# A change to a kernel

A Trainium2 kernel in raw Bass. Each change is traced through the code before it is run; then its result is given, and at the end why.

## The inputs

From the reference program:

~~~python
D_MODEL = 1024
BATCH = 1
SEQ = 1024
DEPTH = 1
DEC_BATCH = 8
DEC_SEQ = 1
PAST_LEN = 8192
PAGE_SIZE = 128
MIX_WIDTH = D_MODEL
A_WIDTH = 3 * MIX_WIDTH // 8
A_HEADS = 4
A_HEAD_DIM = A_WIDTH // A_HEADS
CHUNK = 128
B_WIDTH = 3 * MIX_WIDTH // 8
B_BLOCKS = 8
B_BLOCK_DIM = B_WIDTH // B_BLOCKS
CONV_WIDTH = 4
LRU_C = 8.0
C_WIDTH = MIX_WIDTH - A_WIDTH - B_WIDTH
C_HEADS = 4
C_HEAD_DIM = C_WIDTH // C_HEADS
N_MEM = 256
IN_WIDTH = 3 * A_WIDTH + 2 * B_WIDTH + 2 * C_WIDTH
EPS = 1e-6
kernel_name = "hymba_gmlp_rglru_memxattn_step"
_drawn_inputs = setup_inputs
def setup_inputs(seed: int = 0) -> dict:
    key = jax.random.key(seed)
    ks = jax.random.split(key, 32)
    f32 = jnp.float32
    nrm = lambda k, s, sc: jax.random.normal(k, s, f32) * sc
    a_init = jax.random.uniform(ks[20], (DEPTH, B_WIDTH), f32, 0.9, 0.999)
    return {
        "x_prompt": nrm(ks[0], (BATCH, SEQ, D_MODEL), 1.0),
        "x_sample": nrm(ks[1], (DEC_BATCH, DEC_SEQ, D_MODEL), 1.0),
        "mem_prompt": nrm(ks[2], (BATCH, N_MEM, D_MODEL), 1.0),
        "cache_mem_k": nrm(ks[3], (DEPTH, DEC_BATCH, N_MEM, C_HEADS, C_HEAD_DIM), 1.0),
        "cache_mem_v": nrm(ks[4], (DEPTH, DEC_BATCH, N_MEM, C_HEADS, C_HEAD_DIM), 1.0),
        "state_conv": nrm(ks[5], (DEPTH, DEC_BATCH, CONV_WIDTH - 1, B_WIDTH), 1.0),
        "state_h": nrm(ks[6], (DEPTH, DEC_BATCH, B_WIDTH), 0.5),
        "g_pre": 1.0 + nrm(ks[7], (DEPTH, D_MODEL), 0.02),
        "g_post": 1.0 + nrm(ks[8], (DEPTH, D_MODEL), 0.02),
        "w_in": nrm(ks[9], (DEPTH, D_MODEL, IN_WIDTH), D_MODEL ** -0.5),
        "w_out": nrm(ks[10], (DEPTH, MIX_WIDTH, D_MODEL), MIX_WIDTH ** -0.5),
        "g_v": 1.0 + nrm(ks[11], (DEPTH, A_WIDTH), 0.02),
        "w_s": nrm(ks[12], (DEPTH, A_HEADS, CHUNK, CHUNK), CHUNK ** -0.5),
        "b_s": 1.0 + nrm(ks[13], (DEPTH, A_HEADS, CHUNK), 0.02),
        "w_conv": nrm(ks[14], (DEPTH, CONV_WIDTH, B_WIDTH), CONV_WIDTH ** -0.5),
        "b_conv": nrm(ks[15], (DEPTH, B_WIDTH), 0.01),
        "w_a": nrm(ks[16], (DEPTH, B_BLOCKS, B_BLOCK_DIM, B_BLOCK_DIM), B_BLOCK_DIM ** -0.5),
        "b_a": nrm(ks[17], (DEPTH, B_WIDTH), 0.01),
        "w_x": nrm(ks[18], (DEPTH, B_BLOCKS, B_BLOCK_DIM, B_BLOCK_DIM), B_BLOCK_DIM ** -0.5),
        "b_x": nrm(ks[19], (DEPTH, B_WIDTH), 0.01),
        "lru_lambda": jnp.log(a_init) - jnp.log1p(-a_init),
        "g_mem": 1.0 + nrm(ks[21], (DEPTH, D_MODEL), 0.02),
        "w_mk": nrm(ks[22], (DEPTH, D_MODEL, C_WIDTH), D_MODEL ** -0.5),
        "w_mv": nrm(ks[23], (DEPTH, D_MODEL, C_WIDTH), D_MODEL ** -0.5),
    }
def setup_inputs(seed=0):
    import zlib
    import numpy as np
    out = dict(_drawn_inputs(seed))
    spreads = {}
    factors = {'g_post': 38.735,
     'g_v': 25.641,
     'b_s': 45.084,
     'b_a': 22.797,
     'b_x': 8.0,
     'g_mem': 20.508,
     'cache_mem_k': 3.904,
     'cache_mem_v': 3.118}
    for name, (base, spread) in spreads.items():
        noise = np.random.default_rng([zlib.crc32(name.encode()), seed]).standard_normal(out[name].shape)
        drawn = base * np.exp(spread * noise) if base else spread * noise
        out[name] = __import__('jax').numpy.asarray(drawn.astype(out[name].dtype))
    for name, factor in factors.items():
        out[name] = (out[name] * factor).astype(out[name].dtype)
    return out
~~~

## The kernel

This version passes the check below. Parts that the changes do not touch are left out, as marked.

~~~python
from contextlib import ExitStack
import numpy as np
import concourse.bass as bass
from concourse import mybir
F = mybir.dt.float32
R = mybir.dt.float32r
ALU = mybir.AluOpType
ACT = mybir.ActivationFunctionType
AX = mybir.AxisListType
P = 128
DM = 1024
NT, NS = 1024, 8
TT = NT + NS
KT = DM // P
NG = 3
GN = TT // NG
NCH = NT // P
LASTC = TT - P
WF = 2 * P
NL = 32
EPS = 1e-6
NM, MT = 256, 2
NH, HD = 4, 64
AH, AD = 4, 96
AW = AH * AD
# ... lines 26 to 39 left out
GD, GS = 3 * P, 5 * 32
GW = GD + GS + P
class Tally:
    def __init__(self, eng, sem):
        self.eng, self.sem, self.base, self.k = eng, sem, 0, 0
# ... lines 45 to 47 left out
    def wait(self):
        self.eng.wait_ge(self.sem, self.base + self.k)
# ... lines 50 to 52 left out
def build(nc, d):
    with ExitStack() as ctx:
        def sb(name, shape, dt=F):
            return ctx.enter_context(nc.sbuf_tensor(name, shape, dt))
        def sem(name):
            return ctx.enter_context(nc.semaphore(name))
        x_hi, x_lo = sb("x_hi", [P, KT, TT], R), sb("x_lo", [P, KT, TT], R)
        w_stage = sb("w_stage", [P, 2, DM])
        w_hi, w_lo = sb("w_hi", [P, 2, DM], R), sb("w_lo", [P, 2, DM], R)
        rstdB = sb("rstdB", [P, TT])
        probs = sb("probs", [P, TT])
        with nc.sbuf_tensor("kv", [P, TT], F) as kvf:
# ... lines 65 to 76 stand in the diff
        ones = kvf[:, 4 * P:5 * P]
        p_s = sb("p_s", [32, NM])[:, :]
        par = sb("par", [P, N_PAR])
        ssq, rstd = sb("ssq", [P, MT]), sb("rstd", [P, MT])
        ssv, rstdv = sb("ssv", [P, 36]), sb("rstdv", [P, 36])
        negm = sb("negm", [P, 4])
        sums, rsum = sb("sums", [P, 4]), sb("rsum", [P, 4])
# ... lines 84 to 88 left out
        ps = ctx.enter_context(nc.psum_tensor("ps", [P, 8, 512], F))
        with nc.sbuf_tensor("mixT", [P, KT, TT], F) as mixT, \
             nc.sbuf_tensor("zT", [P, 11, TT], F) as zT, \
             nc.sbuf_tensor("x_ring", [P, 2, TT], F) as x_ring, \
             nc.sbuf_tensor("probsT", [P, TT], F) as probsT:
# ... lines 94 to 122 left out
        zf = zT[:, :, :].rearrange("p a b -> p (a b)")
        memT = zf[:, 2 * TT:2 * TT + KT * NM].rearrange("p (k m) -> p k m", k=KT)
        w_mem = zf[:, 4 * TT:4 * TT + KT * 512].rearrange("p (k m) -> p k m", k=KT)
        mem_nat = zf[:, 8 * TT:8 * TT + MT * DM].rearrange("p (k m) -> p k m", k=MT)
# ... lines 127 to 150 stand in the diff
        def wo_source(n):
            if n in (0, 1, 7):
                return w_stage[:, n % 7, :]
            return wo_early[:, n - 2, :] if n < 6 else zT[:, 0, 0:DM]
        def pc(name, i=0, n=1):
            return par[:, PAR[name] + i:PAR[name] + i + n]
        par_in, rows_in, gatew_in, wsT_in, memn_in = map(sem, (
            "par_in", "rows_in", "gatew_in", "wsT_in", "memn_in"))
        memT_in = [sem(f"memT_in{i}") for i in range(4)]
        wm_in = [sem(f"wm_in{i}") for i in range(4)]
# ... lines 161 to 169 stand in the diff
            "kv_stored", "conv_stored", "h_stored", "vs_stored", "ys_stored"))
        const_set, w_masked, wlo_done, qc_done, xsq_done, whi_done, xhi_done = map(sem, (
            "const_set", "w_masked", "wlo_done", "qc_done", "xsq_done", "whi_done", "xhi_done"))
        xlo_done, memg_done, root_done, xsum_done, rstdB_done = map(sem, (
            "xlo_done", "memg_done", "root_done", "xsum_done", "rstdB_done"))
        kvp_done, kv_done, kTp_done, khi_done, klo_done, vhi_done, vlo_done = map(sem, (
            "kvp_done", "kv_done", "kTp_done", "khi_done", "klo_done", "vhi_done", "vlo_done"))
        mhi_done, mlo_done, wmlo_done = map(sem, ("mhi_done", "mlo_done", "wmlo_done"))
# ... lines 178 to 181 left out
        z_done, z_used, rstdp_done = map(sem, ("z_done", "z_used", "rstdp_done"))
        gcsig_done = sem("gcsig_done")
        sc_done, negm_done, p_done, pTp_done, pThi_done, pTlo_done = map(sem, (
            "sc_done", "negm_done", "p_done", "pTp_done", "pThi_done", "pTlo_done"))
        rsum_done, pn_done, pv_done, fix_done, c_done = map(sem, (
            "rsum_done", "pn_done", "pv_done", "fix_done", "c_done"))
        lam_done, elam_done, nsp_done, conv_done = map(sem, ("lam_done", "elam_done", "nsp_done", "conv_done"))
        gate_done, gate_used, vt_done, vt_used = map(sem, ("gate_done", "gate_used", "vt_done", "vt_used"))
# ... lines 190 to 192 left out
        y_half, ysq_half, yg_half, y_last, x_free = map(sem, ("y_half", "ysq_half", "yg_half", "y_last", "x_free"))
        (oshi_done, os_done, ys_done, yslo_done, ysum_done, yssq_done, ysroot_done, ys_ready,
         xs_in) = map(sem, (
            "oshi_done", "os_done", "ys_done", "yslo_done", "ysum_done", "yssq_done",
            "ysroot_done", "ys_ready", "xs_in"))
        vsq_done, vsum_done, vroot_done, vr_done, vn_done = map(sem, (
            "vsq_done", "vsum_done", "vroot_done", "vr_done", "vn_done"))
        gasig_done, ga_done, gar_done = map(sem, ("gasig_done", "ga_done", "gar_done"))
        sp_done, mix_done, mT_done, a_done = map(sem, ("sp_done", "mix_done", "mT_done", "a_done"))
# ... lines 202 to 210 stand in the diff
            "y_done", "ysq_done", "yms_done", "yroot_done", "y_used", "y_ready"))
        dve_own, act_own = sem("dve_own"), sem("act_own")
        block = ctx.enter_context(nc.Block())
        @block.sync
        def _(sp):
# ... lines 216 to 228 stand in the diff
                    sp.dma_start(w_stage[:, k - 2, WF:DM], d["w_tiles"][k - 2, :, WF:DM]).then_inc(w_in[k - 2], 16)
                sp.dma_start(mixT[:, k, :], d["xT"][:, k, :]).then_inc(ktile_in[k], 16)
            sp.wait_ge(wlo_done, 1)
            load_w(2, 0)
            for i in range(4):
                kk = slice(2 * i, 2 * i + 2)
# ... lines 235 to 237 left out
            sp.wait_ge(wlo_done, 2)
            load_w(3, 1)
            sp.dma_start(rows[:, :], d["rows"].partition_broadcast(P)).then_inc(rows_in, 16)
            sp.dma_start(wsT[:, :, :], d["wsT"]).then_inc(wsT_in, 16)
            sp.dma_start(gate_w[:, :, :], d["gate_w"]).then_inc(gatew_in, 16)
            for u in range(2):
                sp.wait_ge(wlo_done, 3 + u)
                load_w(4 + u, u)
# ... lines 246 to 257 stand in the diff
                    load_w(i * 2 + (6 + u), u)
            for j in range(3):
                sp.wait_ge(z_used, 3 * (T_XB + j + 1))
                sp.dma_start(d["o_conv"][:, j, :], zT[:, 2 + j, NT - 3:TT]).then_inc(conv_stored, 16)
            sp.dma_start(d["o_st"], pc("st_conv", 0, 72)).then_inc(h_stored, 16)
            for m in (12, 13, 14, 15):
                sp.wait_ge(wlo_done, m - 1)
                load_w(m, m % 2)
            sp.wait_ge(wlo_done, 15)
            load_w(16, 0)
            sp.wait_ge(vn_done, 3)
            sp.dma_start(d["o_vs"], v_tok[P - NS:P, 8, :]).then_inc(vs_stored, 16)
            sp.wait_ge(wlo_done, 16)
            load_w(17, 1)
# ... lines 272 to 278 stand in the diff
            def load_wo(n):
                sp.dma_start(wo_source(n), d["w_out"][K_ORDER[n]]).then_inc(ktile_in[n], 16)
            for n in range(4, 6):
# ... lines 282 to 294 stand in the diff
            sp.dma_start(d["o_h"], h_last[:, :, :]).then_inc(h_stored, 16)
            def load_x(c0, slot):
                sp.dma_start(x_ring[:, slot, 0:DM], d["x_all"][bass.ds(c0, P), :]).then_inc(x_in[slot], 16)
# ... lines 298 to 301 left out
            sp.wait_ge(cache_read, 2 * NS)
# ... lines 303 to 305 left out
            with sp.Fori(0, 3) as i:
                for v in range(2):
                    u = 1 - v
                    sp.wait_ge(y_ready, i * 2 + (v + 1))
                    sp.dma_start(d["o_y"][bass.ds(i * (2 * P) + v * P, P), :], y_out[:, u, :]).then_inc(y_stored[u], 16)
# ... lines 311 to 327 left out
        def _(pe):
            def parts(g, slot, k, cols, x, bank):
                wk = slice(k * P, (k + 1) * P)
                for n, (w, xx) in enumerate(((w_hi, x_hi), (w_hi, x_lo), (w_lo, x_hi))):
                    last = pe.matmul(ps[:, bank, 0:GN], w[:, slot, wk], xx[:, k, cols],
                                     start=(x == 0 and n == 0), stop=(x == KT - 1 and n == 2))
                return last
            def gemm(m, g, slot, between=None):
# ... lines 336 to 339 left out
                for x, k in enumerate(K_ORDER if last_use else range(KT)):
                    last = parts(g, slot, k, slice(g * GN, (g + 1) * GN), x, g)
# ... lines 342 to 358 left out
            def start_tiles(m, k):
# ... lines 360 to 363 left out
                for g in range(NG):
                    if m == 0 and k in (1, 2):
                        pe.wait_ge(xglo_done, k * NG + g + 1)
                    last = parts(g, m, k, slice(g * GN, (g + 1) * GN), k, 3 * m + g)
# ... lines 368 to 388 left out
            for k in range(KT):
                pe.wait_ge(mlo_done, k // 2 + 1)
                pe.wait_ge(wmlo_done, k // 2 + 1)
                for mt in range(MT):
                    for n, (a, w) in enumerate(((memT_hi, w_mem_hi), (memT_lo, w_mem_hi),
                                                (memT_hi, w_mem_lo))):
                        last = pe.matmul(ps[:, 3 + mt, :], a[:, k, mt * P:(mt + 1) * P], w[:, k, :],
# ... lines 396 to 400 left out
            for t in range(2):
                for mt in range(MT):
                    last = pe.transpose(ps[:, 5, t * NM + mt * P:t * NM + (mt + 1) * P],
# ... lines 404 to 411 left out
            def values():
                for h in range(NH):
                    even = h % 2 == 0
                    main, low = (slice(HD, 3 * HD), slice(0, 2 * HD))[::1 if even else -1]
                    out = ps[:, 6 + h // 2, (h % 2) * 256:(h % 2 + 1) * 256]
                    for mt in range(MT):
                        x = 2 * h + mt
                        pe.matmul(out, v_z[mt][:, h, main], pT_hi[h // 2][:, x % 4, :],
                                  start=(mt == 0), stop=False, skip_group_check=True)
                        last = pe.matmul(out, v_z[mt][:, h, low], pT_lows[:, x, :],
                                         start=False, stop=(mt == 1), skip_group_check=True)
                last.then_inc(pv_done, 1)
            def sample_scores(n):
                if n == 0:
                    pe.wait_ge(qb_done, 4)
# ... lines 427 to 435 stand in the diff
                for u in range(2):
                    m, s = i * 2 + (ATT0 + u), i * 2 + u
                    pe.wait_ge(qc_done, s * 2 + 2)
                    for t in range(2):
                        for hh in range(2):
                            out = ps[:, 3 + hh, t * NM:(t + 1) * NM]
                            pe.matmul(out, q_st[:, u, hh, t, :], k_hh[:, hh, t, :], start=True, stop=False)
                            last = pe.matmul(out, q_st[:, u, hh, t, :], k_ll[:, hh, t, :], start=False, stop=True)
                            if t == 1:
                                last.then_inc(sc_done, 1)
# ... lines 446 to 453 left out
                    for b in range(2):
                        pe.wait_ge(pn_done, s * 4 + (2 + 2 * b))
                        for n in range(4):
                            last = pe.transpose(ps[:, 5 + b, n * P:(n + 1) * P],
# ... lines 458 to 471 left out
            def gates(j, g):
                pe.wait_ge(glo_done, (3, 6, 8)[j])
                for gate in range(2):
# ... lines 475 to 479 left out
                    at = (GD + 32, GD + GS, GD)[j]
# ... lines 481 to 484 left out
                    if j == 1:
                        pe.matmul(out, gw_hi[:, gate, next_w], strips[j][:, cols], start=False, stop=False)
                        last = pe.matmul(out, gw_lo[:, gate, next_w], strips[j][:, cols], start=False, stop=True)
                    else:
                        rows_in_use = slice(0, 96 if j == 0 else P)
                        last = pe.matmul(out, gw_hi[rows_in_use, gate, next_w], strips[j][rows_in_use, cols],
# ... lines 491 to 496 left out
            def v_transpose(c):
# ... lines 498 to 501 left out
                for j in range(3):
                    last = pe.transpose(ps[:, 6 + c % 2, j * P:(j + 1) * P],
                                        zT[:, 5 + j, col0(c):col0(c) + P], ident[:, :])
                last.then_inc(vt_done, 1)
            for g in range(NG):
                gemm(12, g, 0)
                v_transpose(3 * g)
                v_transpose(3 * g + 1)
# ... lines 510 to 522 stand in the diff
            def spatial(c):
                pe.wait_ge(vn_done, c // 4 + 1)
                pe.wait_ge(vt_used if c < 2 else mix_done, 9 if c < 2 else c - 1)
                for h in range(AH):
                    last = pe.matmul(ps[:, 6 + c % 2, h * AD:(h + 1) * AD], wsT[:, h, :],
                                     v_tok[:, c, h * AD:(h + 1) * AD], start=True, stop=True)
                last.then_inc(sp_done, 1)
# ... lines 530 to 536 left out
            for g in range(NG):
                gemm(15 + (g + 1) // 3, (g + 1) % 3, 1 - (g + 1) // 3)
                if g == 1:
                    pe.wait_ge(sp_norm, 1)
                    pe.wait_ge(gate_used, 12)
                    for mt in range(MT):
                        last = pe.matmul(ps[:, 5, mt * 32:(mt + 1) * 32], p_s[:, mt * P:(mt + 1) * P],
                                         ident[0:32, 0:32], start=True, stop=True)
                    last.then_inc(s3_done, 1)
                for c in range(3 * g, 3 * g + 3):
                    pe.wait_ge(mix_done, 9)
# ... lines 548 to 550 left out
                        pe.wait_ge(gate_used, 12)
                    for j in range(3):
# ... lines 553 to 569 stand in the diff
                    if first:
                        pe.wait_ge(wo_done, x + 1)
                    for n in range(2):
                        last = product(u, k, n, x)
                last.then_inc(y_done, 1)
            def product(u, k, n, x):
                ok, cols = slice(k * P, (k + 1) * P), slice(n * 512, (n + 1) * 512)
                for part, (o, w) in enumerate(((o_hi, wo_hi), (o_hi, wo_lo), (o_lo, wo_hi))):
                    last = pe.matmul(ps[:, 3 * u + n, :], o[:, u, ok], w[:, k, cols],
# ... lines 579 to 583 left out
            for x, k in enumerate(K_ORDER):
                for n in range(2):
# ... lines 586 to 588 left out
                    last = pe.matmul(ps[0:NL, 6 + n, :], o_s[:, k, 0:NL], wo_lo[:, k, cols],
# ... lines 590 to 597 left out
            for n in range(2):
                for x, k in enumerate(K_ORDER):
                    last = product(0, k, n, x)
                last.then_inc(y_half, 1)
        @block.scalar
        def _(act):
# ... lines 604 to 664 left out
            for mt in range(MT):
                act.activation(v_z[mt][:, :, HD:2 * HD], kv[:, mt, 256:512].rearrange("p (h n) -> p h n", h=NH),
                               ACT.Copy).then_inc(vhi_done, 1)
            def split_q(c0, slot):
                for hh in range(2):
                    r = slice(hh * HD, (hh + 1) * HD)
                    act.activation(q_st[r, slot, hh, :, :], zT[r, 0:2, bass.ds(c0, P)], ACT.Copy).then_inc(qhi_done, 1)
# ... lines 672 to 674 left out
            for src in range(2):
                for hh in range(2):
                    r, to = slice(hh * HD, (hh + 1) * HD), (hh + src) % 2
                    act.activation(k_hh[to * HD:(to + 1) * HD, hh, :, :],
                                   ps[r, 5, :].rearrange("p (t n) -> p t n", t=2), ACT.Copy,
                                   scale=-HD ** -0.5).then_inc(khi_done, 1)
            act.wait_ge(const_set, 10)
# ... lines 682 to 694 stand in the diff
                act.wait_ge(kv_stored, 16)
                act.wait_ge(pv_done, pair + 1)
                act.activation(fix[0:HD, :, :], ps[HD:P, 6:8, 0:256], ACT.Copy).then_inc(fix_done, 1)
                act.activation(fix[HD:P, :, :], ps[0:HD, 6:8, 256:512], ACT.Copy).then_inc(fix_done, 1)
            def attention(s, u, after=None, samples=()):
                for h in range(NH):
# ... lines 701 to 708 left out
                for h in range(NH):
                    act.activation(probs[:, h * NM:(h + 1) * NM], probs[:, h * NM:(h + 1) * NM], ACT.Copy,
                                   scale=rsum[:, h:h + 1]).then_inc(pn_done, 1)
# ... lines 712 to 718 stand in the diff
                                   ps[:, 5 + b, :].rearrange("p (x q) -> p x q", x=4), ACT.Copy).then_inc(pThi_done, 1)
# ... lines 720 to 726 stand in the diff
                    corrections(i)
                attention(i * 2 + (v + 1), 1 - v, i * (2 * P) + (v + 2) * P, samples)
            two_more(0, 0, (6, 7))
            act.wait_ge(cache_read, NS)
            act.activation(p_s, ps[32:64, 7, 0:NM], ACT.Copy).then_inc(s1c_done, 1)
            act.wait_ge(snegm_done, 1)
            act.activation(p_s, p_s, ACT.Exp, bias=sst[:, 1:2], scale=HD ** -0.5,
                           accum_out=sst[:, 2:3]).then_inc(sp_exp, 1)
# ... lines 735 to 739 left out
            act.activation(gw_hi[:, :, :], gate_w[:, :, :], ACT.Copy).then_inc(ghi_done, 1)
# ... lines 741 to 759 left out
            def decay(j):
                act.wait_ge(gate_used, 6 * (j + 1))
                act.wait_ge(placed, 2 * j)
                act.activation(s_th, s_rs[j], ACT.Tanh, scale=nsp[:, j:j + 1]).then_inc(decay_done, 1)
                act.activation(s_a2, s_rs[j], ACT.Exp, scale=lt[:, 5, j:j + 1]).then_inc(decay_done, 1)
                act.wait_ge(decay_done, 3 * j + 2)
                act.activation(s_rs[j], s_rs[j], ACT.Exp, scale=nsp[:, j:j + 1]).then_inc(decay_done, 1)
# ... lines 767 to 772 left out
            def root_b(j):
                act.wait_ge(rest_done, j + 1)
                act.activation(s_th, s_th, ACT.Sqrt, scale=-1.0).then_inc(root_b_done, 1)
# ... lines 776 to 806 left out
            root_b(0)
            gate_sigmoids(1, 0)
            gate_sigmoids(1, 1)
# ... lines 810 to 821 stand in the diff
                act.wait_ge(z_used, 3 * (T_GB + g + 1))
# ... lines 823 to 833 stand in the diff
            def y_stats(c, u):
# ... lines 835 to 837 left out
                act.activation(probs[:, 0:DM].rearrange("p (a b) -> p a b", a=2), ps[:, 3 * u:3 * u + 2, :],
# ... lines 839 to 884 left out
        def _(pool):
# ... lines 886 to 926 left out
            pool.affine_select(out=wsT[:, :, :], in_=wsT[:, :, :], compare_op=ALU.is_ge, fill=0.0, base=0,
                               pattern=[[0, AH], [1, P]], channel_multiplier=-1).then_inc(w_masked, 1)
# ... lines 929 to 941 left out
            pool.wait_ge(scan_done, 2)
# ... lines 943 to 948 stand in the diff
            def low_o(c0, slot):
                pool.tensor_tensor(o_lo[:, slot, :].rearrange("p (k n) -> p k n", k=KT),
                                   mixT[:, :, bass.ds(c0, P)],
                                   o_hi[:, slot, :].bitcast(F).rearrange("p (k n) -> p k n", k=KT),
                                   ALU.subtract).then_inc(o_done, 1)
            def add_x(c, u, arrived):
                pool.wait_ge(y_used, c + 2)
                pool.wait_ge(x_in[u], arrived)
                pool.tensor_tensor(y_out[:, u, :], y_out[:, u, :], x_ring[:, u, 0:DM], ALU.add).then_inc(y_ready, 1)
# ... lines 958 to 960 left out
            pool.tensor_tensor(o_s[:, :, NL:2 * NL], mixT[:, :, TT - NL:TT], o_s[:, :, 0:NL].bitcast(F),
                               ALU.subtract).then_inc(os_done, 1)
# ... lines 963 to 971 left out
        def _(dve):
# ... lines 973 to 979 left out
            def grp(g):
                return slice(g * GN, (g + 1) * GN)
# ... lines 982 to 1043 left out
            for hh in range(2):
                r = slice(hh * HD, (hh + 1) * HD)
                for to in range(2):
                    dve.scalar_tensor_tensor(k_ll[to * HD:(to + 1) * HD, hh, :, :],
                                             ps[r, 5, :].rearrange("p (t n) -> p t n", t=2), -HD ** -0.5,
                                             k_hh[r, hh, :, :].bitcast(F), ALU.mult, ALU.subtract).then_inc(klo_done, 1)
            def gate_c(j):
                dve.wait_ge(gcsig_done, j + 1)
                dve.tensor_tensor(mixT[:, 6 + j, :], mixT[:, 6 + j, :], sig_c[j], ALU.mult)
            for g in range(NG):
                evac(3, g, mixT[:, 7, grp(g)])
            dve.wait_ge(q_done, 2)
            for t in range(2):
                for hh in range(2):
# ... lines 1058 to 1069 stand in the diff
                dve.wait_ge(s2_done, 1)
                own.link(dve.tensor_reduce(sst[:, 0:1], p_s, AX.X, ALU.max))
                dve.tensor_scalar(sst[:, 1:2], sst[:, 0:1], -HD ** -0.5, None, ALU.mult).then_inc(snegm_done, 1)
            def sample_norm():
                dve.wait_ge(sp_exp, 1)
                own.link(dve.reciprocal(sst[:, 3:4], sst[:, 2:3]))
                dve.tensor_scalar(p_s, p_s, sst[:, 3:4], None, ALU.mult).then_inc(sp_norm, 1)
            def attended(pair):
                dve.wait_ge(fix_done, 2 * pair + 2)
                own.mark(dve.tensor_tensor(fix[0:HD, :, :], ps[0:HD, 6:8, 0:256], fix[0:HD, :, :], ALU.add))
                dve.tensor_tensor(fix[HD:P, :, :], ps[HD:P, 6:8, 256:512], fix[HD:P, :, :], ALU.add).then_inc(pv_read, 1)
# ... lines 1081 to 1086 left out
            def attend(m, s, dst, between=(None,) * 3, samples=()):
                u = s % 2
                for hh in range(2):
                    dve.wait_ge(sc_done, s * 2 + (hh + 1))
                    dve.tensor_reduce(negm[:, 2 * hh:2 * hh + 2],
                                      ps[:, 3 + hh, :].rearrange("p (t n) -> p t n", t=2), AX.X,
# ... lines 1093 to 1099 stand in the diff
                    between[0]()
                evac(m, 0, dst(0))
                if between[1]:
                    between[1]()
                evac(m, 1, dst(1))
                for b in range(2):
                    dve.wait_ge(pThi_done, s * 2 + (b + 1))
                    dve.tensor_tensor(pT_lows[:, 4 * b:4 * b + 4, u * P:(u + 1) * P],
                                      ps[:, 5 + b, :].rearrange("p (x q) -> p x q", x=4),
                                      pT_hi[b][:, :, u * P:(u + 1) * P].bitcast(F), ALU.subtract).then_inc(pTlo_done, 1)
                if between[2]:
                    between[2]()
                evac(m, 2, dst(2))
            def convolve(j):
# ... lines 1114 to 1127 left out
                def third():
                    own.wait()
# ... lines 1130 to 1137 stand in the diff
                attend(m, m - ATT0, lambda g: zT[:, m - 2, grp(g)], convolve(m - 7))
            def decay_rates():
                dve.wait_ge(elam_done, 1)
                own.link(dve.tensor_scalar(lt[:, 3, :], lt[:, 1, :], 2.0, None, ALU.add))
# ... lines 1142 to 1178 left out
            def rest(j):
                dve.wait_ge(decay_done, 3 * (j + 1))
                dve.scalar_tensor_tensor(s_th, s_a2, 1.0, s_th, ALU.add, ALU.mult).then_inc(rest_done, 1)
            def scan(j):
                dve.wait_ge(root_b_done, j + 1)
                dve.wait_ge(ixc_done, j + 1)
                r, i = s_rs[j], s_is[j]
                own.link(dve.tensor_tensor(i, i, s_th, ALU.mult))
                dve.tensor_tensor_scan(s_th[:, 0:NT], r[:, 0:NT], i[:, 0:NT], 0.0, ALU.mult, ALU.add).then_inc(scan_done, 1)
                own.link(dve.tensor_tensor(s_th[:, NT:TT], r[:, NT:TT], pc("st_h", 8 * j, 8), ALU.mult))
                dve.tensor_tensor(s_th[:, NT:TT], s_th[:, NT:TT], i[:, NT:TT], ALU.add).then_inc(scan_done, 1)
# ... lines 1190 to 1210 left out
            def mixed(c):
                vc = v_tok[:, c, :].rearrange("p (h n) -> p h n", h=AH)
# ... lines 1213 to 1215 left out
            def mixed_samples():
                vc = v_tok[:, NCH, :].rearrange("p (h n) -> p h n", h=AH)
# ... lines 1218 to 1250 left out
            def times_a(c):
                dve.wait_ge(mT_done, c + 1)
                n, a = (P, 0) if c < NCH else (NS, P - NS)
                dve.tensor_tensor(mixT[:, 0:3, c * P:c * P + n],
                                  ps[:, MIX_BANKS[c % 3], 0:AW].rearrange("p (j n) -> p j n", j=3)[:, :, a:a + n],
                                  mixT[:, 0:3, c * P:c * P + n], ALU.mult).then_inc(a_done, 1)
            dve.wait_ge(gar_done, 3)
            dve.wait_ge(gate_done, 12)
            evac(15, 0, zT[:, 10, grp(0)])
# ... lines 1260 to 1275 stand in the diff
                dve.tensor_tensor(out, ps[:, g, 0:GN], out, ALU.mult).then_inc(z_used, 1)
            dve.wait_ge(a_done, 9)
            def close_b(j):
                dve.wait_ge(placed, 2 * (j + 1))
                dve.wait_ge(gbm_done, j + 1)
                dve.tensor_tensor(mixT[:, 3 + j, :], mixT[:, 3 + j, :], zT[:, 8 + j, :], ALU.mult).then_inc(b_done, 1)
            for g in range(NG):
# ... lines 1283 to 1295 stand in the diff
                dve.wait_ge(wohi_done, n + 1)
                dve.tensor_tensor(wo_lo[:, k, 0:DM], wo_source(n), wo_hi[:, k, 0:DM].bitcast(F),
                                  ALU.subtract).then_inc(wo_done, 1)
            times_u(18, 0)
            times_u(18, 1)
# ... lines 1301 to 1311 stand in the diff
                low_wo(n)
# ... lines 1313 to 1323 left out
            dve.tensor_tensor(y_s, ps[0:NL, 6:8, :], probsT[0:NL, 0:DM].rearrange("p (a b) -> p a b", a=2),
                              ALU.add).then_inc(ysum_done, 1)
# ... lines 1326 to 1333 left out
            base = own.base + own.k
# ... lines 1335 to 1382 left out
        for at, width, out, rows in ((GD, 32, 256, ((32, 224), (64, 224), (96, 224))),
                                     (GD + GS - 32, 32, 96, ((0, 128), (32, 128), (64, 128))),
                                     (GD + GS, P, 128, ((0, 256), (32, 256), (64, 96), (96, 96)))):
# ... lines 1386 to 1417 left out
    hh = r["o_h"].transpose(1, 0, 2).reshape(AW, 1 + NS)
# ... lines 1419 to 1423 left out
~~~

## The check

Each version is built for the chip and then run in the instruction-level simulator with its race detector on. The run must end, and the outputs must be finite and agree with the reference within bounds. A version can fail by a data race, a semaphore race, a deadlock, NaN or inf, wrong values, a read of memory that it has not written, or a refusal by the build. The simulator fills memory that was never written with NaN and refuses most reads of bytes that still belong to an earlier tile.

## Change 1, to the kernel above

~~~diff
--- before.py
+++ after.py
@@ -65,12 +65,13 @@
             pass
         s_r1 = sb("s_r1", [P, TT], R)
         kv = kvf[:, 0:MT * 512].rearrange("p (m n) -> p m n", m=MT)
-        small_T = sb("small_T", [P, 64])
-        rows = sb("rows", [P, AW + 8])
+        fold = sb("fold", [64, 32])
         with nc.sbuf_tensor("gate_w", [P, 2, GW], F) as gate_w:
             pass
         gw_lo, gw_hi = sb("gw_lo", [P, 2, GW], R), sb("gw_hi", [P, 2, GW], R)
-        wsT = sb("wsT", [P, AH, P])
+        with nc.sbuf_tensor("rows", [P, AW + 8], F) as rows, nc.sbuf_tensor("wsT", [P, AH, P], F) as wsT:
+            pass
+        pv_r = sb("pv_r", [P, 1024], R)
         ident = sb("ident", [P, P])
         eps = sb("eps", [P, 1])
         fix = kvf[:, 0:4 * P].rearrange("p (t n) -> p t n", t=2)
@@ -127,24 +128,27 @@
         sig_c = (zT[:, 3, :], zT[:, 4, :])
         v_tok = zf[:, TT:TT + 9 * AW].rearrange("p (c n) -> p c n", c=9)
         v_sq = probsT[:, 0:2 * AW].rearrange("p (c n) -> p c n", c=2)
-        cache_ring = zf[:, 5 * TT:5 * TT + 6 * 512].rearrange("p (c n) -> p c n", c=6)
         wo_early = zf[:, TT:TT + 4 * DM].rearrange("p (c n) -> p c n", c=4)
         x_s, y_s = zT[0:NL, 8, 0:DM], kv[0:NL, :, :]
         y_out = zf[:, 5 * TT:5 * TT + 2 * DM].rearrange("p (c n) -> p c n", c=2)
         g_post = zf[:, 7 * TT:7 * TT + DM]
         s_r, s_i, s_th = zT[:, 0, :], probs[:, :], probsT[:, :]
         s_a2, s_sig = x_ring[:, 0, :], zT[:, 1, :]
-        pT_s = small_T[:, :].rearrange("p (m n) -> p m n", m=2)
         s_rs, s_is = (s_r, zT[:, 5, :], s_r), (s_i, zT[:, 6, :], s_i)
         qs = gw_hi[:, :, :].rearrange("p a b -> p (a b)")[:, 0:1024].rearrange("p (t n) -> p t n", t=2)
+        v_sum = probs[0:64, 0:NM]
+        pv_s = pv_r[:, :].rearrange("p (m n) -> p m n", m=2)
+        def pv_halves(m, low):
+            base = pv_s[:, m, 32 * low:32 * low + 480]
+            return bass.AP(tensor=base.tensor, offset=base.offset, ap=[list(base.ap[0]), [68, NS], [1, NH]])
         def qs_cols(t, hh, low):
             c0 = 2 * t + hh + 32 * low
             return qs[hh * HD:(hh + 1) * HD, t, c0:c0 + 68 * (NS - 1) + 1:68]
-        def k_raw(n):
+        def c_raw(n):
             return zf[:, 5 * TT + 1024 * (n % 3):5 * TT + 1024 * (n % 3) + 512]
-        def k_low(n):
+        def c_low(n):
             return z4_r[:, TT + 1024 * (n % 3):TT + 1024 * (n % 3) + 512]
-        def k_high(n):
+        def c_high(n):
             return z4_r[:, TT + 1024 * (n % 3) + 512:TT + 1024 * (n % 3) + 1024]
         o_hi, o_lo = w_hi, w_lo
         wo_hi, wo_lo = x_hi, x_lo
@@ -161,9 +165,10 @@
         ktile_in = [sem(f"ktile_in{k}") for k in range(KT)]
         w_in = [sem(f"w_in{i}") for i in range(2)]
         x_in = [sem(f"x_in{i}") for i in range(2)]
-        c_in = [sem(f"cache_in{i}") for i in range(6)]
-        KEYS_IN = (3, 3, 2, 0, 0, 0)
+        c_in = [sem(f"cache_in{i}") for i in range(3)]
         qshi_done, ckhi_done, cklo_done = map(sem, ("qshi_done", "ckhi_done", "cklo_done"))
+        pv_zero, pvhi_done, pvlo_done, fold_done, vs_read, vfold_done = map(sem, (
+            "pv_zero", "pvhi_done", "pvlo_done", "fold_done", "vs_read", "vfold_done"))
         gpost_in = sem("gpost_in")
         y_stored = [sem(f"y_stored{i}") for i in range(2)]
         kv_stored, conv_stored, h_stored, vs_stored, ys_stored = map(sem, (
@@ -202,9 +207,9 @@
         decay_done, rest_done, root_b_done, scan_done, placed = map(sem, (
             "decay_done", "rest_done", "root_b_done", "scan_done", "placed"))
         gbsig_done, b_done = map(sem, ("gbsig_done", "b_done"))
-        qb_done, s1c_done, s2_done, snegm_done, sp_exp, sp_norm, s3_done, s3c_done, cs_done = map(sem, (
+        qb_done, s1c_done, s2_done, snegm_done, sp_exp, sp_norm, s3_done, cs_done = map(sem, (
             "qb_done", "s1c_done", "s2_done", "snegm_done", "sp_exp", "sp_norm", "s3_done",
-            "s3c_done", "cs_done"))
+            "cs_done"))
         cache_read = sem("cache_read")
         wohi_done, wo_done, ohi_done, o_done = map(sem, ("wohi_done", "wo_done", "ohi_done", "o_done"))
         y_done, ysq_done, yms_done, yroot_done, y_used, y_ready = map(sem, (
@@ -216,13 +221,10 @@
             def load_w(m, slot):
                 sp.dma_start(w_stage[:, slot, :], d["w_tiles"][m]).then_inc(w_in[slot], 16)
             def load_cache(n):
-                if n >= 6:
-                    sp.wait_ge(cache_read, NS + n - 5)
-                sp.dma_start(cache_ring[:, n % 6, :], d["vc"][n]).then_inc(c_in[n % 6], 16)
-            def load_k(n):
                 if n >= 3:
                     sp.wait_ge(cache_read, n - 2)
-                sp.dma_start(k_raw(n), d["kcT"][n]).then_inc(c_in[n % 3], 16)
+                src = d["kcT"][n] if n < NS else d["vc"][n - NS]
+                sp.dma_start(c_raw(n), src).then_inc(c_in[n % 3], 16)
             sp.dma_start(w_first, d["w_first"]).then_inc(wfirst_in, 16)
             for k in range(KT):
                 if k in (2, 3):
@@ -246,12 +248,12 @@
             sp.wait_ge(kv_done, 2)
             sp.dma_start(d["o_kv"], kv).then_inc(kv_stored, 16)
             for n in range(3):
-                load_k(n)
+                load_cache(n)
             for u in range(2):
                 sp.wait_ge(wlo_done, 5 + u)
                 load_w(6 + u, u)
                 for n in (3, 4, 5) if u == 0 else (6, 7):
-                    load_k(n)
+                    load_cache(n)
             with sp.Fori(1, 3) as i:
                 for u in range(2):
                     sp.wait_ge(wlo_done, i * 2 + (5 + u))
@@ -272,7 +274,7 @@
             sp.wait_ge(wlo_done, 17)
             load_w(18, 0)
             sp.wait_ge(scan_done, 4)
-            for n in range(6):
+            for n in range(NS, NS + 3):
                 load_cache(n)
             sp.wait_ge(mT_done, 9)
             sp.wait_ge(a_done, 9)
@@ -282,13 +284,16 @@
                 load_wo(n)
             sp.wait_ge(wlo_done, 18)
             load_wo(1)
-            sp.wait_ge(wlo_done, 19)
-            load_wo(0)
-            load_cache(6)
-            load_cache(7)
+            load_cache(NS + 3)
+            load_cache(NS + 4)
             sp.wait_ge(gbm_done, 3)
             for n in range(2, 4):
                 load_wo(n)
+            load_cache(NS + 5)
+            sp.wait_ge(wlo_done, 19)
+            load_wo(0)
+            load_cache(NS + 6)
+            load_cache(NS + 7)
             sp.wait_ge(scan_done, 6)
             load_wo(6)
             sp.wait_ge(placed, 6)
@@ -427,9 +432,9 @@
                 pe.wait_ge(cklo_done, n + 1)
                 for t in range(2):
                     keys, at, ends = slice(t * NM, (t + 1) * NM), n * 64, n == NS - 1 and t == 1
-                    pe.matmul(ps[0:64, 7, 0:NM], qs[:, t, at:at + 64], k_high(n)[:, keys],
+                    pe.matmul(ps[0:64, 7, 0:NM], qs[:, t, at:at + 64], c_high(n)[:, keys],
                               start=(n == 0 and t == 0), stop=ends, skip_group_check=True)
-                    last = pe.matmul(ps[0:32, 7, 0:NM], qs[:, t, at:at + 32], k_low(n)[:, keys],
+                    last = pe.matmul(ps[0:32, 7, 0:NM], qs[:, t, at:at + 32], c_low(n)[:, keys],
                                      start=False, stop=ends, skip_group_check=True)
                 last.then_inc(cache_read, 1)
             def two_chunks(i, samples=((), (), ())):
@@ -510,13 +515,15 @@
                 gates(0, g)
                 v_transpose(3 * g + 2)
             def sample_values(n):
-                pe.wait_ge(c_in[n % 6], 16 * (n // 6 + 1 + KEYS_IN[n % 6]))
-                for t in range(2):
-                    at = (t * NS + n) * NH
-                    for mt in range(MT):
-                        last = pe.matmul(ps[:, 7, at:at + NH],
-                                         cache_ring[:, n % 6, mt * NM + t * P:mt * NM + (t + 1) * P],
-                                         pT_s[:, mt, n * NH:(n + 1) * NH], start=(mt == 0), stop=(mt == 1))
+                if n == 0:
+                    pe.wait_ge(pvlo_done, 1)
+                pe.wait_ge(cklo_done, NS + n + 1)
+                for mt in range(MT):
+                    rest, at, ends = slice(mt * NM, (mt + 1) * NM), n * 64, n == NS - 1 and mt == 1
+                    pe.matmul(ps[0:64, 7, 0:NM], pv_s[:, mt, at:at + 64], c_high(NS + n)[:, rest],
+                              start=(n == 0 and mt == 0), stop=ends, skip_group_check=True)
+                    last = pe.matmul(ps[0:32, 7, 0:NM], pv_s[:, mt, at:at + 32], c_low(NS + n)[:, rest],
+                                     start=False, stop=ends, skip_group_check=True)
                 last.then_inc(cache_read, 1)
             for g in range(NG):
                 gemm(13, g, 1)
@@ -553,17 +560,23 @@
                         last = pe.transpose(ps[:, MIX_BANKS[c % 3], j * P:(j + 1) * P],
                                             v_tok[:, c, j * P:(j + 1) * P], ident[:, :])
                     last.then_inc(mT_done, 1)
-            pe.wait_ge(s3c_done, 1)
             for g in range(1, NG):
                 gemm(16, g, 0)
                 pe.wait_ge(a_done, 9)
                 gates(2, g - 1)
-            for g, samples in enumerate(((0, 1), (2,), (3, 4), (5,), (6,), (7,))):
+            sample_values(0)
+            for g, samples in enumerate(((1,), (2,), (3, 4), (5,), (6, 7), ())):
                 gemm(17 + g // 3, g % 3, 1 - g // 3)
                 if g == 0:
                     gates(2, 2)
                 for n in samples:
                     sample_values(n)
+            pe.wait_ge(vs_read, 1)
+            pe.wait_ge(fold_done, 1)
+            for t in range(2):
+                last = pe.matmul(ps[:, 7, NM + t * 32:NM + (t + 1) * 32], v_sum[:, t * P:(t + 1) * P], fold[:, :],
+                                 start=True, stop=True)
+            last.then_inc(vfold_done, 1)
             def project(c, u, first=False):
                 pe.wait_ge(o_done, c + 1)
                 for x, k in enumerate(K_ORDER):
@@ -682,13 +695,13 @@
             for t in range(2):
                 for hh in range(2):
                     act.activation(qs_cols(t, hh, 0), zT[hh * HD:(hh + 1) * HD, t, NT:TT], ACT.Copy).then_inc(qshi_done, 1)
-            def high_k(n):
+            def high_c(n):
                 act.wait_ge(c_in[n % 3], 16 * (n // 3 + 1))
-                act.activation(k_high(n), k_raw(n), ACT.Copy).then_inc(ckhi_done, 1)
+                act.activation(c_high(n), c_raw(n), ACT.Copy).then_inc(ckhi_done, 1)
             for j in range(2):
                 if j == 1:
                     for n in range(3):
-                        high_k(n)
+                        high_c(n)
                 act.wait_ge(z_used, 3 * (T_GC + j + 1))
                 act.activation(sig_c[j], mixT[:, 6 + j, :], ACT.Sigmoid).then_inc(gcsig_done, 1)
             def corrections(pair):
@@ -712,7 +725,7 @@
                 if after is not None:
                     split_q(after, 1 - u)
                 for n in samples:
-                    high_k(n)
+                    high_c(n)
                 for b in range(2):
                     act.wait_ge(pTp_done, s * 2 + (b + 1))
                     act.activation(pT_hi[b][:, :, u * P:(u + 1) * P],
@@ -720,7 +733,7 @@
             split_tile(ATT0 + 1)
             attention(0, 0, P)
             for n in (3, 4, 5):
-                high_k(n)
+                high_c(n)
             def two_more(i, v, samples=()):
                 split_w(i * 2 + (ATT0 + 2 + v), v, i * 16 + 64)
                 if v == 1:
@@ -810,12 +823,15 @@
             place(0)
             split_tile(16)
             gate_sigmoids(1, 2)
+            decay(1)
+            root_b(1)
             strip_highs(strips[2], ((tail, tail, 1), (tail, third, 1)))
             split_xc(2)
-            decay(1)
             act.wait_ge(s3_done, 1)
-            act.activation(small_T[:, :], ps[:, 5, 0:64], ACT.Copy).then_inc(s3c_done, 1)
-            root_b(1)
+            act.wait_ge(pv_zero, 1)
+            for mt in range(MT):
+                act.activation(pv_halves(mt, 0), ps[:, 5, mt * 32:(mt + 1) * 32].rearrange("p (n h) -> p n h", n=NS),
+                               ACT.Copy).then_inc(pvhi_done, 1)
             split_tile(17)
             act.wait_ge(mT_done, 9)
             for g in range(NG):
@@ -823,11 +839,19 @@
                 act.wait_ge(gbm_done, g)
                 act.activation(s_sig, zT[:, 8 + g, :], ACT.Sigmoid).then_inc(gbsig_done, 1)
                 gate_sigmoids(2, g)
+                for n in ((0,), (1, 2), (3,))[g]:
+                    high_c(NS + n)
             place(1)
             split_tile(18)
+            high_c(NS + 4)
             decay(2)
+            high_c(NS + 5)
             root_b(2)
+            for n in (6, 7):
+                high_c(NS + n)
             place(2)
+            act.wait_ge(cache_read, 2 * NS)
+            act.activation(v_sum, ps[0:64, 7, 0:NM], ACT.Copy).then_inc(vs_read, 1)
             def split_o(c0, slot):
                 act.activation(o_hi[:, slot, :].rearrange("p (k n) -> p k n", k=KT),
                                mixT[:, :, bass.ds(c0, P)], ACT.Copy).then_inc(ohi_done, 1)
@@ -943,6 +967,9 @@
             times_rstd(2)
             low_w(16, 0)
             keep_xc(1)
+            pool.wait_ge(mix_done, 9)
+            pool.memset(pv_r[:, :].bitcast(F), 0.0).then_inc(pv_zero, 1)
+            pool.wait_ge(scan_done, 4)
             low_w(17, 1)
             low_w(18, 0)
             keep_xc(2)
@@ -1058,12 +1085,10 @@
                     dve.wait_ge(qshi_done, 2 * t + hh + 1)
                     dve.tensor_tensor(qs_cols(t, hh, 1), zT[hh * HD:(hh + 1) * HD, t, NT:TT],
                                       qs_cols(t, hh, 0).bitcast(F), ALU.subtract).then_inc(qb_done, 1)
-            def low_k(n):
-                dve.wait_ge(ckhi_done, n + 1)
-                dve.tensor_tensor(k_low(n), k_raw(n), k_high(n).bitcast(F), ALU.subtract).then_inc(cklo_done, 1)
-            def low_ks(*samples):
+            def low_cs(*samples):
                 for n in samples:
-                    low_k(n)
+                    dve.wait_ge(ckhi_done, n + 1)
+                    dve.tensor_tensor(c_low(n), c_raw(n), c_high(n).bitcast(F), ALU.subtract).then_inc(cklo_done, 1)
             def sample_bias():
                 dve.wait_ge(s1c_done, 1)
                 dve.tensor_tensor(p_s, ps[0:32, 7, 0:NM], p_s, ALU.add).then_inc(s2_done, 1)
@@ -1093,7 +1118,7 @@
                                       ALU.min).then_inc(negm_done, 1)
                 if u == 0 and s > 0:
                     attended(s // 2 - 1)
-                low_ks(*samples)
+                low_cs(*samples)
                 dve.wait_ge(p_done, s * 4 + 4)
                 dve.reciprocal(rsum[:, :], sums[:, :]).then_inc(rsum_done, 1)
                 if between[0]:
@@ -1130,8 +1155,8 @@
                     tap(3).then_inc(conv_done, 1)
                 return first, second, third
             attend(ATT0, 0, lambda g: zT[:, 2, grp(g)],
-                   (lambda: gate_c(0), lambda: gate_c(1), lambda: low_ks(3, 4, 5)), (0, 1, 2))
-            attend(5, 1, lambda g: zT[:, 3, grp(g)], (None, lambda: low_ks(6, 7), sample_bias))
+                   (lambda: gate_c(0), lambda: gate_c(1), lambda: low_cs(3, 4, 5)), (0, 1, 2))
+            attend(5, 1, lambda g: zT[:, 3, grp(g)], (None, lambda: low_cs(6, 7), sample_bias))
             sample_norm()
             attend(6, 2, lambda g: zT[:, 4, grp(g)])
             for m in (7, 8, 9):
@@ -1260,16 +1285,21 @@
             evac(15, 1, zT[:, 10, grp(1)])
             for c in range(3):
                 times_a(c)
+            rest(1)
+            scan(1)
             evac(15, 2, zT[:, 10, grp(2)])
             for c in range(3, 6):
                 times_a(c)
-            rest(1)
             strip_lows(strips[2], ((tail, second, 1),), 8)
-            dve.wait_ge(rest_done, 2)
             low_xc(2)
+            for mt in range(MT):
+                dve.wait_ge(pvhi_done, MT)
+                low = dve.tensor_tensor(pv_halves(mt, 1), ps[:, 5, mt * 32:(mt + 1) * 32].rearrange("p (n h) -> p n h", n=NS),
+                                        pv_halves(mt, 0).bitcast(F), ALU.subtract)
+            low.then_inc(pvlo_done, 1)
+            dve.tensor_tensor(fold[:, :], ident[0:64, 0:32], ident[0:64, 32:64], ALU.add).then_inc(fold_done, 1)
             for c in range(6, 9):
                 times_a(c)
-            scan(1)
             def times_u(m, g):
                 out = mixT[:, m - T_U, grp(g)]
                 dve.wait_ge(z_done, 3 * m + g + 1)
@@ -1283,13 +1313,19 @@
                 times_u(16, g)
                 dve.wait_ge(gbsig_done, g + 1)
                 dve.tensor_tensor(zT[:, 8 + g, :], zT[:, 8 + g, :], s_sig, ALU.mult).then_inc(gbm_done, 1)
+                if g > 0:
+                    low_cs(*((NS,), (NS + 1, NS + 2))[g - 1])
             times_u(17, 0)
+            low_cs(NS + 3)
             close_b(0)
+            low_cs(NS + 4)
+            times_u(17, 1)
             rest(2)
-            times_u(17, 1)
+            low_cs(NS + 5)
             close_b(1)
             times_u(17, 2)
             scan(2)
+            low_cs(NS + 6, NS + 7)
             close_b(2)
             def low_wo(n):
                 k = K_ORDER[n]
@@ -1301,11 +1337,11 @@
             low_wo(0)
             low_wo(1)
             times_u(18, 2)
-            dve.wait_ge(cache_read, 2 * NS)
+            dve.wait_ge(vfold_done, 1)
             for t in range(2):
                 for hh in range(2):
                     r = slice(hh * HD, (hh + 1) * HD)
-                    got = ps[r, 7, t * 32:(t + 1) * 32].rearrange("p (n h) -> p n h", h=NH)[:, :, 2 * t + hh]
+                    got = ps[r, 7, NM + t * 32:NM + (t + 1) * 32].rearrange("p (n h) -> p n h", h=NH)[:, :, 2 * t + hh]
                     dve.tensor_tensor(mixT[r, 6 + t, NT:TT], got, mixT[r, 6 + t, NT:TT],
                                       ALU.mult).then_inc(cs_done if t + hh < 2 else y_used, 1)
             for n in range(2, KT):
~~~

### Trace

1. The hunks in order.
   - Allocation: `small_T` goes. `fold` [64,32] and `pv_r` [P,1024] R arrive. `rows` and `wsT` are opened and closed, so `pv_r` lies over them.
   - Views: `cache_ring` and `pT_s` go. `v_sum`, `pv_s`, `pv_halves`, `c_raw`, `c_low` and `c_high` appear.
   - Semaphores: `c_in` drops to 3 and `s3c_done` goes. `pv_zero`, `pvhi_done`, `pvlo_done`, `fold_done`, `vs_read` and `vfold_done` are new.
   - SP: one `load_cache` for n = 0..15, and the w_out loads are reordered.
   - PE: `sample_values` becomes four R matmuls into bank 7, the `s3c_done` wait goes, and two fold matmuls are added.
   - ACT: `decay(1)`/`root_b(1)` move up. `pv_halves` copies, `high_c(8..15)` and the `v_sum` copy are added.
   - Pool: memset of `pv_r` and a `scan_done` 4 wait.
   - DVE: `rest(1)`/`scan(1)` move up. pv lows, fold and `low_cs(8..15)` are added, and the final wait is on `vfold_done`.

2. Space. Old: 256 + 1568 + 2048 = 3872 B. New: 128 + 4096 = 4224 B, since `rows` and `wsT` (3616 B) lie beneath `pv_r`. Growth is 352 B. Printed tensors sum to roughly 211,500 B against about 212,992 usable. `N_PAR` and lines 84 to 88 are left out, so the total cannot be formed; a small risk stays.

3. Does the memset of `pv_r` destroy `rows` or `wsT` early? `wsT` is read by `spatial`, whose `sp_done` feeds `mixed`. `rows` feeds the norm and, as its 8 extra columns suggest, the samples (lines hidden). Pool runs `pool.wait_ge(mix_done, 9)` first, and nine is the number of mixes. PE itself treats 9 as all done. The early loads on SP precede all of this.

4. Geometry of `pv_halves`. The column is 68n + h + 32·low, so the last is 476 + 3 + 32 = 511, inside 512. The base slice has 480 elements and its last index is 479. Window n is [64n, 64n+64), with the high at 4n+h and the low at 32+4n+h. For n=0 that is 0..3 and 32..35; for n=7, 476..479 and 508..511, inside 448..511. No other sample enters a window. The remaining bytes are the memset zeros, and ACT waits `pv_zero` before writing.

5. Operands. The stationary is [128 keys, 64], the moving `c_high(NS+n)[:, mt*256:...]` has 256 columns, and the output is [64,256] fp32 in half a bank. The old code read the value tile as mt*NM + t*P, so the 256 columns of each mt are the value dims. Row 4n+h matches the row order of `p_s`, set by `c0 = 2 * t + hh`. The pv low op has one PSUM and one SBUF input, which is legal.

6. Accumulation in bank 7. `start` holds only for n=0, mt=0, on partitions 0..63. That clears both quadrants and sets the columns; the M=32 matmul then adds to rows 0..31. All others have start=False. Intervening `gemm` calls use banks 0..2. The gates' banks are hidden; the earlier code ran `gates(2, 2)` just ahead of the bank 7 values.

7. Fold. `fold[r,c]` is 1 for r=c and r=32+c. So `v_sum.T @ fold` adds high and low rows into columns (n h), at 256 + 32t in bank 7. The DVE reads NM + t*32, the same place. Two start matmuls on disjoint columns accumulate nothing, so the second clearing bits is harmless. K=64 and both operands start at partition 0.

8. Removed `s3c_done` wait: can `gates(2, g - 1)` overwrite bank 5 while it is read? PE runs `pe.wait_ge(a_done, 9)` before `gates(2, g - 1)`. On the DVE, `times_a(6..8)` stand after the pv lows, which follow `pvhi_done` 2 from ACT. The Trainium skill gives VectorE a strict FIFO queue with a drain between ops. The ninth `a_done` therefore covers both readers, and `gemm(16,1)` before it writes bank 1 only.

9. Cache ring. `c_raw` and `c_low` share bytes (the low is in place), with `c_high` beside them. Load n waits `cache_read` n-2, so load 8 waits 6, load 11 waits 9 and load 15 waits 13: sample n-3 is finished. `c_in` waits: n=8 gives 48 on c_in[2] (loads 2, 5, 8); n=15 gives 96 on c_in[0] (0, 3, 6, 9, 12, 15). Each load is issued after its predecessor's use, so no two share the count. `zT` 5 and 6 also hold `s_rs[1]` and `s_is[1]`; `scan_done` 4 precedes loads 8..10, and `high_c` follows the load.

10. Deadlock, early part. ACT `root_b(1)` waits `rest_done` 2. DVE `rest(1)` waits `decay_done` 6 and stands after `times_a(2)`, which needs `gemm(15,1)` and its transposes. ACT `decay(1)` precedes it and needs gate_used 12 and placed 2. `scan(1)` follows `root_b(1)`. The Pool memset needs `keep_xc(1)` (body hidden) and mix_done 9. ACT `split_xc(2)` and DVE `low_xc(2)` both come before their pv waits. `low_w(17)` waits scan_done 4, with `scan(1)` requiring nothing visible of tile 17.

11. Deadlock, values.
   - `sample_values(0)` needs cklo 9: DVE issues `low_cs(8)` at g=1, and ACT `high_c(8)` is in its g=0.
   - PE then reaches `gemm(17,0)` and `gates(2,2)`, which ACT g=2 wants. ACT g=2 needs gbm_done 2, raised before `low_cs(8)`.
   - Load 11 needs cache_read 9, from sample 0. Load 12 needs 10: sample 1 uses `low_cs(9)` in DVE g=2.
   - Sample 4 needs `low_cs(12)`, after `close_b(0)`. `high_c(12)` is after `split_tile(18)`, whose slot 0 is free after tile 16.
   - Load 13 needs 11, after gbm_done 3. `rest(2)` waits `decay(2)`, placed ahead of `high_c(13)` on ACT.
   - Load 14 waits wlo_done 19, which needs `split_tile(18)`, already passed. Load 15 needs 13, from sample 4 after `gemm(17,2)`.
   - Samples 6 and 7 need cklo 15 and 16, after `scan(2)`; the PE steps it stands behind, such as `gates(2,2)` and `gemm(17,2)`, come earlier on PE.

12. Tail. ACT waits cache_read 16, then writes `v_sum`. PE has `gemm(18,2)` between, then waits `vs_read`, which ACT raises before any w_out split. No circle. `v_sum` lies in `probs` = `s_i` of `scan(2)`; ACT writes it after `place(2)`, whose body is hidden but which must follow the scan it copies. The next `probs` writer shown is `y_stats`, fed by `y_done`, which PE raises after the fold. The DVE reads `got` only after `vfold_done`.

13. Was anything left reading the old order? The w_out loads keep their guards: 1 after wlo 18, 0 after 19, 2 and 3 after gbm 3 (the `s_sig` area). Moving `decay(1)` ahead of `split_xc(2)` is safe for sources, since the DVE `low_xc(2)` read them after `decay(1)` already.

14. Weighing. The riskiest new access is the DVE read of bank 5 after the removed wait, closed by `pe.wait_ge(a_done, 9)`. Next is `pv_r` over `rows`/`wsT`, closed by `mix_done` 9. Residual doubts are the space total and the bodies of `keep_xc` and `place`. No fault follows from the printed lines; a pass is forecast.

Verdict before the run: it passes the check (chance of passing: 77 in 100).

### Result

The version passed the check.

## Why change 1 passed

A near version failed with a data race:

~~~text
PsumBankConflict: PSUM bank conflict (core 0): DVE READ(ps) and the earlier Activation READ(ps) both use PSUM bank 5, partitions 0-31, and nothing orders them: the earlier instruction is Activation instruction #241 and engine DVE is only synchronized with Activation instructions through #240.
Prior Instruction I-2710 : ACT Activation out=[dt.float32r@pv_r_set+512:[[1024, 128], [68, 8], [1, 4]]] in=[dt.float32@ps_set+2592:[[4096, 128], [1, 32]], 0, 1, 0] func=ActivationFunctionType.Copy  update:S[pvhi_done]++1
[cut]
~~~

From that version to this one:

~~~diff
--- before.py
+++ after.py
@@ -1294,5 +1294,5 @@
             low_xc(2)
             for mt in range(MT):
-                dve.wait_ge(pvhi_done, mt + 1)
+                dve.wait_ge(pvhi_done, MT)
                 low = dve.tensor_tensor(pv_halves(mt, 1), ps[:, 5, mt * 32:(mt + 1) * 32].rearrange("p (n h) -> p n h", n=NS),
                                         pv_halves(mt, 0).bitcast(F), ALU.subtract)
~~~

The place that could most easily break is PSUM bank 5, where both score-transpose blocks lie. ACT copies them one after the other through `pv_halves(mt, 0)`, and the DVE then subtracts from the same columns. The two blocks are disjoint, 0..31 and 32..63, but they share one bank.

In the near version, `dve.wait_ge(pvhi_done, mt + 1)` let the DVE start on block 0 after one increment. ACT's second copy could then still be reading bank 5. The message names that copy: its input `ps_set+2592` is 5·512 + 32, block mt=1, and its output is `pv_r_set+512`. The DVE was synchronized only through ACT instruction #240, and the copy is #241. The data dependency was right; only the bank was shared.

`dve.wait_ge(pvhi_done, MT)` holds the first DVE read until both copies are complete. The deciding rule comes from the message and from the Trainium skill's PSUM page alike: two engines may not access one bank and 32-partition quadrant at once, read against read included.

PE's next `gates(2, g - 1)` is held by `pe.wait_ge(a_done, 9)`. The DVE issues the last `times_a` after these reads, so that wait replaces the removed `s3c_done` wait. The passing kernel before the change had a single ACT copy of the transposed sample scores in bank 5 and no DVE read of them there.

On a chip. No chip run of this version is shown, and a pass in the simulator leaves that open.

The trace in hindsight. The forecast was right. Step 8 comes nearest: it notes that the pv lows follow "`pvhi_done` 2 from ACT" and closes the PE side by `a_done` 9. It uses the count only to cover PE's overwrite; no step asks whether the DVE's first read can meet ACT's second read of bank 5, which is the risk that this wait closes.

One number in step 2 is false: "roughly 211,500 B". The printed tensors without `par` come to 210,692 B. The build accepted the allocation, so the space doubt is settled. The bodies of `keep_xc` and `place`, and the readers of `rows`, were left out; the simulator run found no fault there.

To carry over. When a second engine is added as a reader behind another engine that reads the same PSUM bank and quadrant in several instructions, check that its first read waits for the last of them, because disjoint columns of one bank and quadrant still collide.
